# A change to a kernel

A Trainium2 kernel in raw Bass. Each change is traced through the code before it is run; then its result is given, and at the end why.

## The inputs

From the reference program:

~~~python
D_MODEL = 1024
BATCH = 1
SEQ = 256
DEPTH = 2
HEAD_DIM = 64
D_MIX = D_MODEL
GROUP_W = D_MIX // 4
N_HEADS_A = GROUP_W // HEAD_DIM
N_HEADS_B = GROUP_W // HEAD_DIM
N_GROUPS_C = 4
N_GROUPS_D = 4
MOBA_BLOCK = 256
MOBA_TOPK = 3
QBLOCK = 128
ROPE_THETA = 500000.0
ROPE_DIM = HEAD_DIM // 4
SGU_CHUNK = 128
POOL_WINDOWS = (2, 4, 8, 16)
D_FF = 2816
CONV_WIDTH = 3
DN_ALPHA = (2 * DEPTH) ** 0.25
DN_BETA = (8 * DEPTH) ** -0.25
LN_EPS = 1e-5
IN_SIZES = (GROUP_W, GROUP_W, GROUP_W, GROUP_W, GROUP_W, GROUP_W, N_HEADS_B, GROUP_W, GROUP_W, GROUP_W)
IN_SPLITS = tuple(int(s) for s in np.cumsum(IN_SIZES)[:-1])
N_IN = int(sum(IN_SIZES))
CHUNK = 64
DN_HEADS = 8
DN_DK = 128
DN_DV = 128
DN_WIDTH = DN_HEADS * DN_DK
CONV_K = 4
SA_HEADS = 8
SA_HD = 128
SA_WIDTH = SA_HEADS * SA_HD
IDX_HEADS = 8
IDX_HD = 64
TOPK_MAX = 256
Q_BLOCK = 128
XA_HEADS = 4
XA_HD = 256
XA_WIDTH = XA_HEADS * XA_HD
N_MEM = 256
ROPE_DIV = 4
D_FF_2 = ((8 * D_MODEL // 3 + 255) // 256) * 256
def setup_inputs(seed=0):
    out = dict(first_inputs(seed))
    for name, value in second_inputs(seed + 1).items():
        if name != "x":
            out[name + "_2"] = value
    return out
def setup_inputs(seed=0):
    import zlib
    import numpy as np
    out = dict(_drawn_inputs(seed))
    spreads = {}
    factors = {'b_forget': 33.104,
     'sgu_ln_g': 3.576,
     'sgu_ln_b': 5.495,
     'norm_mem_2': 8.0,
     'dn_norm_2': 14.483,
     'norm_final_2': 8.074,
     'norm_ffn_2': 5.857}
    for name, (base, spread) in spreads.items():
        noise = np.random.default_rng([zlib.crc32(name.encode()), seed]).standard_normal(out[name].shape)
        drawn = base * np.exp(spread * noise) if base else spread * noise
        out[name] = __import__('jax').numpy.asarray(drawn.astype(out[name].dtype))
    for name, factor in factors.items():
        out[name] = (out[name] * factor).astype(out[name].dtype)
    return out
~~~

## The kernel

This version passes the check below. Parts that the changes do not touch are left out, as marked.

~~~python
from contextlib import ExitStack
import numpy as np
import concourse.bass as bass
from concourse import mybir
F32 = mybir.dt.float32
F32R = mybir.dt.float32r
I32 = mybir.dt.int32
ALU = mybir.AluOpType
ACT = mybir.ActivationFunctionType
AX_X = mybir.AxisListType.X
P = 128
T = 256
# ... lines 13 to 15 left out
DEPTH = 2
# ... lines 17 to 21 left out
ALPHA = (2 * DEPTH) ** 0.25
# ... lines 23 to 31 left out
HALVES = 4
# ... lines 33 to 35 left out
    at, out = 0, {}
# ... lines 37 to 65 left out
    at = t[None, None, None, :]
# ... lines 67 to 123 left out
def lay_first(i):
    w_in, w_o, w_up, w_down = i["w_in"], i["w_o"], i["w_up"], i["w_down"]
    gate = np.zeros((DEPTH, D, P), np.float32)
# ... lines 127 to 140 left out
    par = np.zeros((DEPTH, P, NPC1), np.float32)
    def cols(name, a):
        par[:, :, PC1[name]] = a.reshape(DEPTH, -1, P).transpose(0, 2, 1)
    for name in ("ln1_g", "ln1_b", "ln2_g", "ln2_b", "conv_b", "pool_scale"):
        cols(name, i[name])
    cols("conv_w", i["conv_w"].reshape(DEPTH, -1))
    par[:, 0:4, PC1["b_forget"]] = i["b_forget"][:, :, None]
    par[:, :, PC1["sgu_wT"]] = i["sgu_w"].transpose(0, 3, 1, 2).reshape(DEPTH, P, -1)
    par[:, :, PC1["sgu_b"]] = np.repeat(i["sgu_b"].reshape(DEPTH, 2, 2, P).transpose(0, 2, 1, 3).reshape(DEPTH, 2, 256), 64, axis=1)
    par[:, :, PC1["pool_w"]] = i["pool_w"].reshape(DEPTH, 2, P, 64).transpose(0, 2, 1, 3).reshape(DEPTH, P, -1)
# ... lines 151 to 182 left out
    def at(self, name, *key):
        sem = self.handle(name)
        return sem, (self.known[(name, *key)] if self.known else 1)
class Area:
    def __init__(self, nc, start, end):
        self.nc, self.at, self.end = nc, start, end
# ... lines 189 to 209 left out
class Stream:
    def __init__(self, sig, raw, hi, lo, units):
        self.sig, self.raw, self.hi, self.lo, self.units = sig, raw, hi, lo, units
        self.sources, self.halves, self.ends, self.begun, self.hooks = [], [], {}, {}, {}
        for u in units:
# ... lines 215 to 221 left out
            for (engine, after), hook in u.hooks.items():
                self.hooks[engine, u.last + 1 + after] = hook
# ... lines 224 to 226 left out
    def by_tokens(self, last):
        first = last + 1 - HALVES
# ... lines 229 to 231 left out
        sig = self.sig
# ... lines 233 to 238 left out
    def high(self, act, h):
        if h >= len(self.halves):
            return
        sig = self.sig
        n, i, u, j = self.halves[h]
        act.wait_ge(*sig.at(f"loaded{n % RAWS}", n))
        if h >= HALVES:
            act.wait_ge(*sig.at("product", h - HALVES))
        act.activation(self.hi[:, h % HALVES, :], self.raw[:, n % RAWS, i * HW:(i + 1) * HW], ACT.Copy
                       ).then_inc(*sig.up("high", h))
    def low(self, pool, h):
        if h >= len(self.halves):
            return
        sig = self.sig
        n, i, u, j = self.halves[h]
        pool.wait_ge(*sig.at("high", h))
        pool.tensor_tensor(self.lo[:, h % HALVES, :], self.raw[:, n % RAWS, i * HW:(i + 1) * HW],
                           self.hi[:, h % HALVES, :].bitcast(F32), ALU.subtract).then_inc(*sig.up("low", h))
    def act(self, act, pos):
        for q in range(self.at_act, pos // 2 + 1):
            for h in (range(HALVES) if q == 0 else (q + HALVES - 1,)):
                self.high(act, h)
            if q in self.ends and self.ends[q].act is not None:
                self.ends[q].act(act)
        self.at_act = max(self.at_act, pos // 2 + 1)
    def pool(self, pool, pos):
        for q in range(self.at_pool, pos // 2 + 1):
            if q in self.begun and self.begun[q].early is not None:
                self.begun[q].early(pool)
            for h in (range(HALVES) if q == 0 else (q + HALVES - 1,)):
# ... lines 269 to 279 left out
    def pe(self, pe, pos):
        sig = self.sig
        for p in range(self.at_pe, min(pos, len(self.parts))):
# ... lines 283 to 291 left out
            hi, lo = self.hi[:, h % HALVES, :], self.lo[:, h % HALVES, :]
# ... lines 293 to 316 left out
            if part == 1:
                mm.then_inc(*sig.up("product", h))
        self.at_pe = max(self.at_pe, pos)
class Mixer1:
    def __init__(self, net, l):
        self.net, self.l = net, l
# ... lines 323 to 326 left out
        sig = net.sig
        def copied(name, dst, bank, unit):
            def act(act):
                act.wait_ge(*sig.at("product", unit().last))
                act.activation(dst, bank[:, :].rearrange("p (i t) -> p i t", i=2), ACT.Copy).then_inc(*sig.up("in_out", l, name))
            return act
        def gate(act):
            act.wait_ge(*sig.at("product", self.u["gate"].last))
            act.activation(self.bf[:, :], b4[0:4, 0:T], ACT.Copy).then_inc(*sig.up("in_out", l, "gate"))
        def gelu_cu(act):
            act.wait_ge(*sig.at("product", self.u["cu"].last))
            act.activation(self.cu[:, :, :], b7[:, :].rearrange("p (i t) -> p i t", i=2), ACT.Gelu
                           ).then_inc(*sig.up("in_out", l, "cu"))
        def cvdp(act):
            act.wait_ge(*sig.at("product", self.u["cvdp"].last))
# ... lines 342 to 345 left out
        def abv(act):
            act.wait_ge(*sig.at("product", self.u["abv"].last))
# ... lines 348 to 365 left out
        for n, (k, after) in enumerate(((4, "sgu"), (6, "pool"), (0, "A"), (2, "B"))):
            u[f"o{n}"] = Unit([(chunk(l, f"o{n}"), 2)], (n * 2, n == 3), [v[:, k:k + 2, :] for v in ys],
                              [net.y[:, tt * D:(tt + 1) * D] for tt in range(TT)],
                              [("y_low", l, after, 0), ("y_low", l, after, 1)], more=("o", l))
# ... lines 370 to 374 left out
        self.units = [u[n] for n in ("gate", "cvdp", "cu", "aq", "ak", "bq", "bk", "abv", "o0", "o1", "o2", "o3")]
        self.groups = [("A", 0, self.aqk, 0, 0), ("A", 1, self.aqk, 0, 0), ("B", 0, self.bqk, 2, 256), ("B", 1, self.bqk, 2, 256)]
    def at(self, half):
        return 2 * (self.u["gate"].first + half)
    def pe(self, pe):
        net, l, sig = self.net, self.l, self.net.sig
        K, main, m = net.K, net.main, net.mem1
# ... lines 382 to 495 left out
    def act(self, act):
        net, l, sig = self.net, self.l, self.net.sig
        main, m = net.main, net.mem1
# ... lines 499 to 523 left out
            act.wait_ge(*sig.at("par_loaded", 0))
        lf = m["lf"]
        act.wait_ge(*sig.at("absed", l))
        act.activation(lf[:, 2, :], lf[:, 1, :], ACT.Exp, scale=-1.0).then_inc(*sig.up("forget_exp", l))
        act.wait_ge(*sig.at("forget_exp", l))
        act.activation(lf[:, 2, :], lf[:, 2, :], ACT.Ln, bias=1.0).then_inc(*sig.up("logged", l))
        main.act(act, self.at(7))
        act.wait_ge(*sig.at("cv_var", l))
        act.activation(m["sd"][:, :], m["ms"][:, :], ACT.Sqrt).then_inc(*sig.up("cv_root", l))
        main.act(act, self.at(8))
        act.wait_ge(*sig.at("banded", l))
        act.activation(m["pooled"][:, :, :], net.pool_bank[:, :].rearrange("p (i t) -> p i t", i=2), ACT.Copy
                       ).then_inc(*sig.up("pooled", l))
        main.act(act, self.at(10))
        act.wait_ge(*sig.at("pool_mixed", l))
        if l:
            act.wait_ge(*sig.at("x_tok", "ln2", l - 1, 3))
        for i in range(2):
            act.activation(net.ys[0][:, 6 + i, :], net.pool_bank[:, i * 256:(i + 1) * 256], ACT.Copy,
                           scale=net.prm(l, "pool_scale")[:, i:i + 1]).then_inc(*sig.up("y_high", l, "pool", i))
        main.act(act, self.at(13))
        high("sgu", 0, net.ys[0][:, 4:6, :], m["sgu"][:, :, :], ("sgu_done", l))
        main.act(act, self.at(14))
        exponentials(0)
        main.act(act, self.at(16))
        exponentials(1)
        main.act(act, self.at(17))
        turned_copy(0)
        main.act(act, self.at(18))
        exponentials(2)
        main.act(act, self.at(19))
        turned_copy(1)
        exponentials(3)
        main.act(act, self.at(20))
        weighted_high(0)
        turned_copy(2)
        main.act(act, self.at(21))
        weighted_high(1)
        main.act(act, self.at(22))
        turned_copy(3)
# ... lines 564 to 570 stand in the diff
        main.pool(pool, self.at(4))
        pool.wait_ge(*sig.at("par_loaded", l))
        pool.affine_select(out=m["wT"][:, :, :], in_=net.prm(l, "sgu_wT").rearrange("p (g t) -> p g t", g=4),
                           compare_op=ALU.is_ge, fill=0.0, base=0, pattern=[[0, 4], [1, P]],
                           channel_multiplier=-1).then_inc(*sig.up("tril", l))
        main.pool(pool, self.at(27))
    def dve(self, dve):
        net, l, sig = self.net, self.l, self.net.sig
        K, main, m, prm = net.K, net.main, net.mem1, net.prm
        step = net.dve_chain.step
        lf = m["lf"]
        y, ab, lg = lf[:, 0, :], lf[:, 1, :], lf[:, 2, :]
        def weigh(g):
            name, qt, qk, y0, v0 = self.groups[g]
            nk = (qt + 1) * P
            sm = m["sm"][g][:, :, 0:nk]
            v = net.s1[g][:, 0:4 * nk].rearrange("p (h k) -> p h k", h=4)
            if name == "B":
                mask = m["forget"][:, qt, :, 0:nk]
            else:
                mask = K("causal").rearrange("p (q k) -> p q k", q=2)[:, qt:qt + 1, 0:nk].to_broadcast([P, 4, nk])
            dve.wait_ge(*sig.at("scored", l, g))
            if g >= 2:
                dve.wait_ge(*sig.at("turned", l, g - 2))
            dve.tensor_tensor(sm, v, mask, ALU.add).then_inc(*sig.up("masked", l, g))
            dve.wait_ge(*sig.at("masked", l, g))
            step(dve.tensor_reduce(m["mx"][:, g, :], sm, AX_X, ALU.max))
            dve.tensor_scalar(m["mx"][:, g, :], m["mx"][:, g, :], -0.125, None, ALU.mult).then_inc(*sig.up("shifted", l, g))
        def normalise(g):
            name, qt, qk, y0, v0 = self.groups[g]
            nk = (qt + 1) * P
            sm = m["sm"][g][:, :, 0:nk]
            dve.wait_ge(*sig.at("exped", l, g))
            step(dve.reciprocal(m["rc"][:, g, :], m["sum"][:, g, :]))
            dve.tensor_tensor(sm, sm, m["rc"][:, g, :].unsqueeze(2).to_broadcast([P, 4, nk]), ALU.mult
                              ).then_inc(*sig.up("normed", l, g))
        def rope(j):
            raw = self.aqk[:, 2 * j:2 * j + 2, :]
            dve.wait_ge(*sig.at("rotated", l, j))
            r = m["rope"][:, j, :, :]
# ... lines 611 to 684 left out
class Feed1:
    def __init__(self, net, l):
        self.net, self.l = net, l
        sig, chunk, m = net.sig, net.chunk1, net.mem1
# ... lines 689 to 691 left out
        self.units = []
        ready = net.norm_ready("ln1", l)
        def conv_unit(n, i, val):
# ... lines 695 to 700 left out
            def late(act, n):
# ... lines 702 to 708 left out
                else:
                    act.wait_ge(*sig.at("hid", l, i))
                    if i >= 3:
                        act.wait_ge(*sig.at("product", self.down[i - 3].last))
                    act.activation(net.hs1[0][:, 2 * (i % 3):2 * (i % 3) + 2, :], m["hid"][:, i % 2, :, :], ACT.Copy
                                   ).then_inc(*sig.up("hid_high", l, i))
            def act(act):
                act.wait_ge(*sig.at("product", u.last))
                if n >= 3:
                    act.wait_ge(*(sig.at("hid", l, (n - 3) // 2) if (n - 3) % 2 else sig.at("silu", l, (n - 3) // 2)))
                for j in range(2):
                    ins = act.activation(cb[:, j, :], view[:, j, :], ACT.Identity, scale=taps[:, 2, c0 + j:c0 + j + 1],
                                         bias=bias[:, c0 + j:c0 + j + 1])
                ins.then_inc(*sig.up("affine", l, n))
                if n:
                    late(act, n - 1)
                if n == 21:
                    late(act, n)
# ... lines 727 to 750 left out
                dve.tensor_tensor(net.hs1[1][:, 2 * (i % 3):2 * (i % 3) + 2, :], m["hid"][:, i % 2, :, :],
                                   net.hs1[0][:, 2 * (i % 3):2 * (i % 3) + 2, :].bitcast(F32), ALU.subtract
                                   ).then_inc(*sig.up("hid_low", l, i))
            return dve
        def state_low(dve, i):
            low(i)(dve)
        self.down = []
        for i in range(11):
            for val in (False, True):
                self.units.append(conv_unit(2 * i + val, i, val))
            if 0 < i < (11 if l < DEPTH - 1 else 9):
                self.units.append(self.add_down(i - 1))
        last = next(u for u in reversed(self.units) if u.layout == "features")
        for i in ((10,) if l < DEPTH - 1 else (8, 9, 10)):
            self.units.append(self.add_down(i))
        value = last.dve
        def last_low(dve):
            value(dve)
            state_low(dve, 10)
        last.dve = last_low
    def add_down(self, i):
        net, l = self.net, self.l
        u = Unit([(net.chunk1(l, f"down{i}"), 2)], (2 * i, i == 10), [v[:, 2 * (i % 3):2 * (i % 3) + 2, :] for v in net.hs1],
                 [net.y[:, tt * D:(tt + 1) * D] for tt in range(TT)],
                 [("hid_low", l, i)] + (list(net.down_need(l)) if i == 0 else []), more=("down", l))
        self.down.append(u)
        return u
    def end(self):
        return 2 * (self.units[-1].last + 1)
    def pe(self, pe):
        self.net.main.pe(pe, self.end())
    def after_unit(self, n):
        return 2 * (self.units[n].last + 1)
    def sp(self, sp):
        net, sig, m = self.net, self.net.sig, self.net.mem2
        return
    def act(self, act):
        net, sig, m, main = self.net, self.net.sig, self.net.mem2, self.net.main
        if self.l == DEPTH - 1:
            main.act(act, self.after_unit(16))
# ... lines 791 to 797 stand in the diff
            step = net.dve_chain.step
            magic = 1.5 * 2.0 ** 23
            c1 = 6.28125
            c2 = float((np.float32(2 * np.pi - c1).view(np.int32) // 4096 * 4096).astype(np.int32).view(np.float32))
            c3 = 2 * np.pi - c1 - c2
            pos, a, k, h = m["pos"][:, :], m["angle"][:, :, :], m["turns"][:, :, :], m["half_sine"][:, :, :]
            main.dve(dve, self.after_unit(4))
            dve.wait_ge(*sig.at("pos_loaded"))
            step(dve.tensor_copy(pos, m["turns"][:, 0, :].bitcast(I32)))
            for j in range(2):
                ins = dve.tensor_scalar(a[:, j, :], pos, net.K("freq")[:, j:j + 1], None, ALU.mult)
            step(ins)
            main.dve(dve, self.after_unit(7))
            step(dve.tensor_scalar(k, a, 1.0 / (2 * np.pi), magic, ALU.mult, ALU.add))
            step(dve.tensor_scalar(k, k, magic, None, ALU.subtract))
            main.dve(dve, self.after_unit(10))
            for c in (c1, c2):
                step(dve.scalar_tensor_tensor(a, k, -c, a, ALU.mult, ALU.add))
            main.dve(dve, self.after_unit(13))
            step(dve.scalar_tensor_tensor(a, k, -c3, a, ALU.mult, ALU.add))
            dve.tensor_scalar(a, a, 3.1415925, -3.1415925, ALU.min, ALU.max).then_inc(*sig.up("reduced"))
            main.dve(dve, self.after_unit(19))
            dve.wait_ge(*sig.at("sined", 1))
            step(dve.tensor_tensor(h, h, h, ALU.mult))
            main.dve(dve, self.after_unit(22))
            step(dve.tensor_scalar(net.tables[:, 0:2, :], h, -2.0, 1.0, ALU.mult, ALU.add))
        main.dve(dve, self.end())
    def pool(self, pool):
        self.net.main.pool(pool, self.end())
class Norm1:
    def __init__(self, net, key, l, y, after):
        self.net, self.key, self.l, self.y, self.after = net, key, l, y, after
        self.tb = [net.bank[i] for i in range(4)]
        self.more = ("o" if key == "ln1" else "down", l)
    def end(self):
        return 2 * (self.after().last + 1)
    def pe(self, pe):
        net, sig, k_l = self.net, self.net.sig, (self.key, self.l)
        net.main.pe(pe, self.end())
        net.repeat(pe, self.tb[3], 14)
        for tt in range(TT):
            if tt:
                net.repeat(pe, net.bank[4], 7)
            for k in range(KD):
                if k % 4 == 0:
                    pe.wait_ge(*(sig.at("xn", *k_l, k // 4) if tt else sig.at("xn_act", *k_l, k // 4)))
                mm = pe.transpose(self.tb[k // 2][:, (k % 2) * T + tt * P:(k % 2) * T + (tt + 1) * P],
                                  net.xn[:, tt, k * P:(k + 1) * P], net.K("ident"))
                if tt == 1 and k % 2:
                    mm.then_inc(*sig.up("turned_x", *k_l, k // 2))
    def act(self, act):
        net, sig, k_l = self.net, self.net.sig, (self.key, self.l)
        net.main.act(act, self.end() - 6)
        act.preload_act_table_set("sqrt_and_others")
        net.main.act(act, self.end() - 2)
        gain, bias = (net.prm(self.l, f"{self.key}_{n}") for n in "gb")
        for tt in range(TT):
            act.wait_ge(*sig.at("var", *k_l, tt))
# ... lines 856 to 861 stand in the diff
                                   ).then_inc(*sig.up("xn_act", *k_l, half))
        for i in range(4):
            act.wait_ge(*sig.at("turned_x", *k_l, i))
            for j in range(2):
                k = 2 * i + j
                ins = act.activation(net.x[:, k, :], self.tb[i][:, j * T:(j + 1) * T], ACT.Identity, scale=gain[:, k:k + 1],
                                     bias=bias[:, k:k + 1])
            ins.then_inc(*sig.up("xt", *k_l, i))
        net.main.act(act, self.end())
    def dve(self, dve):
        net, sig, k_l = self.net, self.net.sig, (self.key, self.l)
        step = net.dve_chain.step
        def residual(tt, half):
            c = slice(half * HALF, (half + 1) * HALF)
            if tt == TT - 1 and half == 1:
                dve.wait_ge(*sig.at("product", self.after().last))
            else:
                dve.wait_ge(*sig.at("summed", self.more, tt, half))
            if tt == half == 0:
                dve.wait_ge(*(sig.at("x_tok", *self.before(), 3) if self.key == "ln2" or self.l else sig.at("x_tok_loaded")))
            step(dve.scalar_tensor_tensor(net.xtok[:, tt, c], net.xtok[:, tt, c], ALPHA,
                                          self.y[:, tt * D + half * HALF:tt * D + (half + 1) * HALF], ALU.mult, ALU.add))
        def statistics(tt, half):
            step(dve.bn_stats(net.bn[:, tt, half, :], net.xtok[:, tt, half * HALF:(half + 1) * HALF]))
        def variance(tt):
            dve.bn_aggr(net.mv[:, tt, :], net.bn[:, tt, :, :]).then_inc(*sig.up("var", *k_l, tt))
        def inverse(tt):
            dve.wait_ge(*sig.at("var", *k_l, tt))
            dve.wait_ge(*sig.at("root", *k_l, tt))
            step(dve.reciprocal(net.rs[:, tt:tt + 1], net.sd[:, tt:tt + 1]))
        net.main.dve(dve, self.end())
        residual(0, 0)
        statistics(0, 0)
        residual(0, 1)
        statistics(0, 1)
        variance(0)
        residual(1, 0)
        inverse(0)
        dve.scalar_tensor_tensor(net.ms[:, 0:1], net.mv[:, 0, 0:1], -1.0, net.rs[:, 0:1], ALU.mult, ALU.mult
                                 ).then_inc(*sig.up("inverse", *k_l))
# ... lines 902 to 921 left out
        net, sig, k_l = self.net, self.net.sig, (self.key, self.l)
# ... lines 923 to 934 left out
    def sp(self, sp):
        net, sig = self.net, self.net.sig
        if self.key == "ln1" and self.l == DEPTH - 1:
            net.main.send(sp, net.main.halves[self.after().last][0] + 1)
# ... lines 939 to 941 left out
        net.main.send(sp, net.main.halves[self.after().last][0] + 1 + (12 if self.key == "ln1" else 9))
# ... lines 943 to 957 left out
class Norm2:
    def __init__(self, net, key, l, after, more):
        self.net, self.key, self.l, self.after, self.more = net, key, l, after, more
        self.tb = [net.bank[i] for i in range(4)]
        self.gain = net.prm2(l, key)
    def end(self):
        return 2 * (self.after().last + 1)
    def pe(self, pe):
        net, sig, k_l = self.net, self.net.sig, (self.key, self.l)
# ... lines 967 to 976 left out
    def act(self, act):
        net, sig, k_l = self.net, self.net.sig, (self.key, self.l)
        net.main.act(act, self.end() - 6)
        act.preload_act_table_set("sqrt_and_others")
        net.main.act(act, self.end() - 2)
        for tt in range(TT):
            act.wait_ge(*sig.at("x_new", *k_l, tt, 1))
            act.activation(net.xn2[:, tt, :], net.xtok[:, tt, :], ACT.Square, accum_out=net.ms[:, tt:tt + 1]
                           ).then_inc(*sig.up("x_squared", *k_l, tt))
            act.wait_ge(*sig.at("x_squared", *k_l, tt))
            act.activation(net.sd[:, tt:tt + 1], net.ms[:, tt:tt + 1], ACT.Sqrt, scale=1.0 / D, bias=net.K("eps")
                           ).then_inc(*sig.up("root", *k_l, tt))
        act.wait_ge(*sig.at("inverse", *k_l))
        act.activation(net.xn2[:, 1, HALF:D], net.xtok[:, 1, HALF:D], ACT.Copy, scale=net.rs[:, 1:2]).then_inc(*sig.up("xn_act", *k_l))
        for i in range(4):
            act.wait_ge(*sig.at("turned_x", *k_l, i))
            for j in range(2):
                k = 2 * i + j
                ins = act.activation(net.xs[0][:, k, :], self.tb[i][:, j * T:(j + 1) * T], ACT.Copy,
                                     scale=self.gain[:, k:k + 1])
            ins.then_inc(*sig.up("x_turned_high", *k_l, i))
        net.main.act(act, self.end())
    def dve(self, dve):
        net, sig, k_l = self.net, self.net.sig, (self.key, self.l)
        net.main.dve(dve, self.end())
        for tt in range(TT):
            for half in range(2):
                c = slice(half * HALF, (half + 1) * HALF)
                if tt == TT - 1 and half == 1:
                    dve.wait_ge(*sig.at("product", self.after().last))
# ... lines 1007 to 1035 left out
class Border:
    def __init__(self, net, after):
        self.net, self.after = net, after
        self.tb = [[net.bank[4 * tt + i] for i in range(4)] for tt in range(TT)]
        self.gain = net.prm2(0, "norm_mix")
        self.first, self.second = ("ln2", DEPTH - 1), ("norm_mix", 0)
    def end(self):
        return 2 * (self.after().last + 1)
    def pe(self, pe):
        net, sig = self.net, self.net.sig
# ... lines 1046 to 1059 left out
    def act(self, act):
        net, sig, main = self.net, self.net.sig, self.net.main
        def root_first(tt):
            act.wait_ge(*sig.at("var", *self.first, tt))
            act.activation(net.sd[:, tt:tt + 1], net.mv[:, tt, 1:2], ACT.Sqrt, bias=net.K("ln_eps")
                           ).then_inc(*sig.up("root", *self.first, tt))
        def squares(tt):
            for half in range(2):
                c = slice(half * HALF, (half + 1) * HALF)
                act.wait_ge(*sig.at("x_new", *self.second, tt, half))
                act.activation(net.xn2[:, tt, c], net.xtok[:, tt, c], ACT.Square, accum_out=net.bn[:, tt, half, 0:1]
                               ).then_inc(*sig.up("x_squared", *self.second, tt, half))
        def root(tt):
            act.wait_ge(*sig.at("square", *self.second, tt))
            act.activation(net.ms[:, tt:tt + 1], net.ms[:, tt:tt + 1], ACT.Sqrt, scale=1.0 / D, bias=net.K("eps")
                           ).then_inc(*sig.up("root", *self.second, tt))
        def high(tt, i):
            act.wait_ge(*sig.at("turned_x", *self.second, tt, i))
            for j in range(2):
                k = 2 * i + j
                ins = act.activation(net.xs[0][:, k, tt * P:(tt + 1) * P], self.tb[tt][i][:, j * P:(j + 1) * P], ACT.Copy,
                                     scale=self.gain[:, k:k + 1])
            ins.then_inc(*sig.up("x_turned_high", *self.second, tt, i))
        main.act(act, self.end() - 6)
        act.preload_act_table_set("sqrt_and_others")
        root_first(0)
        act.wait_ge(*sig.at("x_new", *self.second, 0, 0))
        main.act(act, self.end() - 4)
        squares(0)
        root(0)
        root_first(1)
        act.wait_ge(*sig.at("inverse", *self.second))
        for half in range(2):
            c = slice(half * HALF, (half + 1) * HALF)
            act.activation(net.xn2[:, 0, c], net.xtok[:, 0, c], ACT.Copy, scale=net.rs[:, 0:1]
                           ).then_inc(*sig.up("xn_act", *self.second, 0, half))
        act.wait_ge(*sig.at("par2_loaded"))
        for i in range(2):
            high(0, i)
        squares(1)
        root(1)
        for tt, i in ((0, 2), (0, 3), (1, 0), (1, 1), (1, 2), (1, 3)):
            high(tt, i)
        main.act(act, self.end())
    def dve(self, dve):
        net, sig = self.net, self.net.sig
        step = net.dve_chain.step
        rows = net.ln_rows["ln2"]
        def statistics(tt, half):
            c = slice(half * HALF, (half + 1) * HALF)
            if tt == TT - 1 and half == 1:
                dve.wait_ge(*sig.at("product", self.after().last))
            else:
                dve.wait_ge(*sig.at("summed", ("down", DEPTH - 1), tt, half))
            if tt == half == 0:
                dve.wait_ge(*sig.at("x_tok", "ln1", DEPTH - 1, 3))
# ... lines 1116 to 1121 left out
        def normed(tt):
            if tt == 0:
                dve.wait_ge(*sig.at("ln_rows_ln2", DEPTH - 1))
# ... lines 1125 to 1175 left out
    def sp(self, sp):
        self.net.main.send(sp, self.net.main.halves[self.after().last][0] + 1 + 5)
class Final:
    def __init__(self, net, after, more):
        self.net, self.after, self.more = net, after, more
    def end(self):
        return 2 * (self.after().last + 1)
    def pe(self, pe):
        self.net.main.pe(pe, self.end())
    def act(self, act):
        net, sig, main = self.net, self.net.sig, self.net.main
        main.act(act, self.end() - 6)
        act.preload_act_table_set("sqrt_and_others")
        for tt in range(TT):
            for half in range(2):
                c = slice(half * HALF, (half + 1) * HALF)
                act.wait_ge(*sig.at("x_new", tt, half))
                act.activation(net.xn2[:, tt, c], net.xtok[:, tt, c], ACT.Square, accum_out=net.bn[:, tt, half, 0:1]
                               ).then_inc(*sig.up("x_squared", tt, half))
            act.wait_ge(*sig.at("square", tt))
            act.activation(net.sd[:, tt:tt + 1], net.ms[:, tt:tt + 1], ACT.Sqrt, scale=1.0 / D, bias=net.K("eps")
                           ).then_inc(*sig.up("root", "final", tt))
            if tt == 0:
                main.act(act, self.end())
    def dve(self, dve):
        net, sig = self.net, self.net.sig
        step = net.dve_chain.step
        net.main.dve(dve, self.end())
        for tt in range(TT):
            for half in range(2):
                c = slice(half * HALF, (half + 1) * HALF)
                if tt == TT - 1 and half == 1:
                    dve.wait_ge(*sig.at("product", self.after().last))
# ... lines 1209 to 1226 left out
    def sp(self, sp):
        net, sig = self.net, self.net.sig
        net.main.send(sp, len(net.main.sources))
        sp.wait_ge(*sig.at("turned_x", "norm_ffn", DEPTH - 1, 3))
# ... lines 1231 to 1237 left out
class Feed2:
    def __init__(self, net, l):
        self.net, self.l = net, l
        sig, chunk, m = net.sig, net.chunk2, net.mem2
        ready = net.norm_ready("norm_ffn", l)
        self.units, self.down = [], []
        def high(act, i):
            act.wait_ge(*sig.at("hid", "second", l, i))
            if i >= 3:
                act.wait_ge(*sig.at("product", self.down[i - 3].last))
# ... lines 1248 to 1254 left out
        def gate_unit(i):
            bank = net.bank[(2 * i) % 4]
            def act(act):
                act.wait_ge(*sig.at("product", u.last))
                if i >= 2:
                    act.wait_ge(*sig.at("hid", "second", l, i - 2))
                act.activation(m["gates"][:, i % 2, :, :], bank[:, :].rearrange("p (i t) -> p i t", i=2), ACT.Silu
                               ).then_inc(*sig.up("silu", "second", l, i))
                if i:
                    high(act, i - 1)
            def dve(dve):
                if i:
                    low(dve, i - 1)
            u = Unit([(chunk(l, f"fin{i}"), 2)], "features", net.xs, bank,
                     [("silu", "second", l, i - 2)] if i >= 2 else [], ready=ready if i == 0 else None, act=act, dve=dve)
            return u
        def value_unit(i):
            bank = net.bank[(2 * i + 1) % 4]
            def act(act):
                if i == 10:
                    high(act, i)
            def dve(dve):
                dve.wait_ge(*sig.at("product", u.last))
                dve.wait_ge(*sig.at("silu", "second", l, i))
                if i >= 2:
                    dve.wait_ge(*sig.at("hid_low", "second", l, i - 2))
                dve.tensor_tensor(m["hid"][:, i % 2, :, :], m["gates"][:, i % 2, :, :],
                                  bank[:, :].rearrange("p (i t) -> p i t", i=2), ALU.mult).then_inc(*sig.up("hid", "second", l, i))
                if i == 10:
                    low(dve, i)
            u = Unit([(chunk(l, f"fval{i}"), 2)], "features", net.xs, bank,
                     [("hid", "second", l, i - 2)] if i >= 2 else [], act=act, dve=dve)
            return u
        for i in range(11):
            self.units += [gate_unit(i), value_unit(i)]
            if 0 < i < (11 if l < DEPTH - 1 else 9):
                self.units.append(self.add_down(i - 1))
        for i in ((10,) if l < DEPTH - 1 else (8, 9, 10)):
            self.units.append(self.add_down(i))
    def add_down(self, i):
        net, l = self.net, self.l
        u = Unit([(net.chunk2(l, f"fout{i}"), 2)], (2 * i, i == 10), [v[:, 2 * (i % 3):2 * (i % 3) + 2, :] for v in net.hs2],
                 [net.y[:, tt * D:(tt + 1) * D] for tt in range(TT)], [("hid_low", "second", l, i)], more=("fout", l))
        self.down.append(u)
        return u
    def end(self):
        return 2 * (self.units[-1].last + 1)
# ... lines 1302 to 1308 stand in the diff
        self.net.main.pool(pool, self.end())
class Mixer2:
    def __init__(self, net, l):
        self.net, self.l = net, l
        sig, chunk, m = net.sig, net.chunk2, net.mem2
        xs, bank = net.xs, net.bank
        u = self.u = {}
        self.order, released = [], {}
        taps = net.prm2(l, "conv_w").rearrange("p (j c) -> p j c", j=4)
        self.conv = []
        def add(name, layout, x, banks_used, release, act=None, dve=None, parts=None, **more):
            need = [released[b] for b in banks_used if b in released]
            out = bank[banks_used[0]] if layout == "features" else [bank[b][:, :] for b in banks_used]
            u[name] = Unit([(chunk(l, n), 2) for n in (parts or [name])], layout, x, out, need, act=act, dve=dve, **more)
            for b in banks_used:
                released[b] = release
            self.order.append(name)
        def two(b):
            return bank[b][:, :].rearrange("p (i t) -> p i t", i=2)
        def rows(act):
            act.wait_ge(*sig.at("product", u["sm"].last))
            for n in range(3):
                act.activation(m["small"][:, n, :], bank[4][32 * n:32 * n + 8, 0:T], ACT.Copy)
            act.activation(m["ik"][:, :], bank[4][:, T:2 * T], ACT.Copy).then_inc(*sig.up("in_out2", l, "sm"))
        add("sm", "features", xs, [4], ("in_out2", l, "sm"), act=rows, ready=net.norm_ready("norm_mix", l))
        def silu(act, c):
            name, hf, dst = self.conv[c]
            act.wait_ge(*sig.at("tapped2", l, c))
            act.activation(dst, m["cb"][:, c % 2, :, :], ACT.Silu).then_inc(*sig.up("silu2", l, c))
            if name[0] in "qk":
                j = 2 * "qk".index(name[0]) + int(name[1]) % 2
                act.wait_ge(*sig.at("silu2", l, c))
                if hf:
                    act.wait_ge(*sig.at("unit_key", l, 0, j))
                act.activation(m["keys"][:, j, :, :], dst, ACT.Square).then_inc(*sig.up("squared", l, hf, j))
        def conv_unit(name, hf, b, before):
            c, n = len(self.conv), int(name[1])
            dst = m["set"][hf]["qkv".index(name[0])][:, 2 * (n % 2):2 * (n % 2) + 2, :]
            self.conv.append((name, hf, dst))
            c0 = 8 * "qkv".index(name[0]) + 2 * n
            cb = m["cb"][:, c % 2, :, :]
            def act(act):
                act.wait_ge(*sig.at("product", u[name].last))
                if c >= 2:
                    act.wait_ge(*sig.at("silu2", l, c - 2))
                for j in range(2):
                    ins = act.activation(cb[:, j, :], two(b)[:, j, :], ACT.Copy, scale=taps[:, 3, c0 + j:c0 + j + 1])
                ins.then_inc(*sig.up("affine2", l, c))
                if before is not None:
                    silu(act, before)
# ... lines 1359 to 1369 left out
        def z_unit(name, hf, b, before):
            n = int(name[1])
            dst = m["set"][hf][3][:, 2 * (n % 2):2 * (n % 2) + 2, :]
            def act(act):
                act.wait_ge(*sig.at("product", u[name].last))
                act.activation(dst, two(b), ACT.Silu).then_inc(*sig.up("in_out2", l, name))
                if before is not None:
                    silu(act, before)
            add(name, "features", xs, [b], ("in_out2", l, name), act=act)
        b, before = 5, None
# ... lines 1380 to 1387 left out
        def plain(name, dst, b, x=xs, rope=None):
            def act(act):
                act.wait_ge(*sig.at("product", u[name].last))
                act.activation(dst, two(b), ACT.Copy).then_inc(*sig.up("in_out2", l, name))
# ... lines 1392 to 1394 left out
        def token_unit(name, dst, bs, x):
            def act(act):
                act.wait_ge(*sig.at("product", u[name].last))
                for tt in range(TT):
                    ins = act.activation(dst[:, tt, :], bank[bs[tt]][:, :], ACT.Copy)
                ins.then_inc(*sig.up("in_out2", l, name))
            add(name, "tokens", x, bs, ("in_out2", l, name), act=act, parts=[name + "0", name + "1"])
        cs, sn = net.tables[:, 0:2, :], net.tables[:, 2:4, :]
        def across_unit(name, dst, b, j):
            cos, sin = (v[:, 0, :].unsqueeze(1).to_broadcast([P, 2, T]) for v in (cs, sn))
            def dve(dve):
                r = m["rope_across"]
                dve.wait_ge(*sig.at("product", u[name].last))
# ... lines 1408 to 1426 left out
        def gate_unit(k, n, b):
            name = f"gl{k}{n}"
            def act(act):
                act.wait_ge(*sig.at("product", u[name].last))
                if 4 * k + n >= 2:
                    q = 4 * k + n - 2
                    act.wait_ge(*sig.at("merged", l, q // 4, q % 4))
                elif n == 0:
                    act.wait_ge(*sig.at("half_bias", l))
                for i in range(2):
                    at = 8 * k + 2 * n + i
                    ins = act.activation(m["gate"][:, n % 2, i, :], two(b)[:, i, :], ACT.Tanh, scale=0.5,
                                         bias=m["half_bias"][:, at:at + 1])
                ins.then_inc(*sig.up("gated", l, k, n))
                if k == 2 and n:
                    merged_high(act, n - 1)
# ... lines 1443 to 1452 left out
        def branch_unit(k, n, b):
            name = f"wb{k}{n}"
            def act(act):
                if k == 2 and n == 3:
                    merged_high(act, 3)
            def dve(dve):
                acc, gate = m["acc"][:, 2 * n:2 * n + 2, :], m["gate"][:, n % 2, :, :]
                dve.wait_ge(*sig.at("product", u[name].last))
# ... lines 1461 to 1499 left out
        self.units = [u[n] for n in self.order]
        self.steps = [self.places(0, 32), self.places(1, 79)]
    def sp(self, sp):
        net, l, sig, m = self.net, self.l, self.net.sig, self.net.mem2
# ... lines 1504 to 1511 left out
        at, out = start, {}
# ... lines 1513 to 1516 left out
    def at(self, half):
        return 2 * (self.u["sm"].first + half)
# ... lines 1519 to 1521 left out
        net, l, sig, m = self.net, self.l, self.net.sig, self.net.mem2
# ... lines 1523 to 1532 left out
        net, l, sig, m = self.net, self.l, self.net.sig, self.net.mem2
# ... lines 1534 to 1542 left out
    def pe(self, pe):
        net, l, sig = self.net, self.l, self.net.sig
        K, main, m, bank = net.K, net.main, net.mem2, net.bank
# ... lines 1546 to 1615 left out
        main.pe(pe, 2 * (self.units[-1].last + 1))
    def prepare_pe(self, pe, hf):
        net, l, sig = self.net, self.l, self.net.sig
        K, main, m, bank = net.K, net.main, net.mem2, net.bank
# ... lines 1620 to 1680 left out
        net, l, sig = self.net, self.l, self.net.sig
        K, main, m, bank = net.K, net.main, net.mem2, net.bank
# ... lines 1683 to 1724 left out
        net, l, sig = self.net, self.l, self.net.sig
        K, main, m, bank = net.K, net.main, net.mem2, net.bank
# ... lines 1727 to 1767 left out
        net, l, sig, m = self.net, self.l, self.net.sig, self.net.mem2
# ... lines 1769 to 1782 left out
        net, l, sig, m = self.net, self.l, self.net.sig, self.net.mem2
# ... lines 1784 to 1795 left out
        net, l, sig, m = self.net, self.l, self.net.sig, self.net.mem2
# ... lines 1797 to 1804 left out
        net, l, sig, m = self.net, self.l, self.net.sig, self.net.mem2
# ... lines 1806 to 1815 left out
        net, l, sig, m = self.net, self.l, self.net.sig, self.net.mem2
# ... lines 1817 to 1824 left out
        net, l, sig, m = self.net, self.l, self.net.sig, self.net.mem2
# ... lines 1826 to 1832 left out
        net, l, sig, m = self.net, self.l, self.net.sig, self.net.mem2
# ... lines 1834 to 1843 left out
    def act(self, act):
        net, l, sig = self.net, self.l, self.net.sig
        K, main, m, bank = net.K, net.main, net.mem2, net.bank
# ... lines 1847 to 1877 left out
        main.act(act, self.at(69))
        self.turned_copy(act, 0)
        self.turned_copy(act, 1)
        main.act(act, self.at(71))
        self.weighted_high(act, 0)
        self.weighted_high(act, 1)
        main.act(act, self.at(75))
        self.exponentials(act, 2)
        self.exponentials(act, 3)
        main.act(act, self.at(78))
        self.turned_copy(act, 2)
        main.act(act, self.at(79))
        self.turned_copy(act, 3)
        main.act(act, self.at(80))
        self.weighted_high(act, 2)
        act.preload_act_table_set("natural_log_exp_and_others")
        for tt in range(TT):
            act.wait_ge(*sig.at("mem_var", l, tt))
            act.activation(m["mem_rs"][:, tt:tt + 1], m["mem_ms"][:, tt:tt + 1], ACT.Ln, bias=K("eps")
                           ).then_inc(*sig.up("mem_log", l, tt))
            act.wait_ge(*sig.at("mem_log", l, tt))
            act.activation(m["mem_rs"][:, tt:tt + 1], m["mem_rs"][:, tt:tt + 1], ACT.Exp, scale=-0.5
                           ).then_inc(*sig.up("mem_root", l, tt))
        main.act(act, self.at(81))
        self.weighted_high(act, 3)
        main.act(act, self.at(83))
        gain = net.prm2(l, "norm_mem")
        for i in range(4):
            act.wait_ge(*sig.at("mem_turned", l, i))
            for k in (2 * i, 2 * i + 1):
                ins = act.activation(m["mn"][0][:, k, :], bank[i][:, (k % 2) * T:(k % 2 + 1) * T], ACT.Copy, scale=gain[:, k:k + 1])
            ins.then_inc(*sig.up("mem_high", l, i))
        main.act(act, self.at(96))
        self.exponentials(act, 4)
        self.exponentials(act, 5)
        main.act(act, self.at(99))
        self.turned_copy(act, 4)
        main.act(act, self.at(100))
        self.turned_copy(act, 5)
        main.act(act, self.at(104))
# ... lines 1918 to 1924 stand in the diff
        h = m["half"]
        main.act(act, self.step_at(hf, "k0"))
        act.wait_ge(*sig.at("diffed", l, hf))
        act.activation(h["e"][:, :, :], h["e"][:, :, :], ACT.Exp).then_inc(*sig.up("decay_made", l, hf))
        for g in range(2):
            main.act(act, self.step_at(hf, f"lower{g}"))
            act.wait_ge(*sig.at("begun_turned", l, hf, g))
            act.activation(h["t"][:, 4 * g:4 * g + 4, :], bank[g][:, 0:T].rearrange("p (n i) -> p n i", n=4), ACT.Copy
                           ).then_inc(*sig.up("t_begun", l, hf, g))
        main.act(act, self.step_at(hf, "solved"))
        act.wait_ge(*sig.at("w_solved", l, hf))
        for c in range(2):
            act.activation(h["w"][:, :, c * CH:(c + 1) * CH], bank[2 + c][:, :].rearrange("p (n i) -> p n i", n=NP), ACT.Copy
                           ).then_inc(*sig.up("w_kept", l, hf, c))
        for c in range(NCH):
            tt, r = c // 2, slice((c % 2) * CH, (c % 2 + 1) * CH)
            if hf == 0:
                main.act(act, self.step_at(hf, f"w{c}"))
                act.preload_act_table_set("natural_log_exp_and_others")
                key_log(1, c, 3)
            main.act(act, self.step_at(hf, f"o{c}"))
            act.wait_ge(*sig.at("o_done", l, hf, c))
            act.activation(h["o"][r, tt * 4:tt * 4 + 4, :], bank[1][r, :].rearrange("p (h d) -> p h d", h=4), ACT.Copy
                           ).then_inc(*sig.up("o_kept", l, hf, c))
            if c % 2:
                act.wait_ge(*sig.at("o_kept", l, hf, c))
                act.activation(h["sq"][:, 4 * tt:4 * tt + 4, :], h["o"][:, 4 * tt:4 * tt + 4, :], ACT.Square
                               ).then_inc(*sig.up("o_squared", l, hf, tt))
        act.preload_act_table_set("natural_log_exp_and_others")
        for tt in range(TT):
            pr = slice(4 * tt, 4 * tt + 4)
            act.wait_ge(*sig.at("o_mean", l, hf, tt))
            act.activation(m["o_ms"][:, pr], m["o_ms"][:, pr], ACT.Ln, scale=1.0 / P, bias=K("eps")
                           ).then_inc(*sig.up("o_log", l, hf, tt))
            act.wait_ge(*sig.at("o_log", l, hf, tt))
            act.activation(m["o_ms"][:, pr], m["o_ms"][:, pr], ACT.Exp, scale=-0.5).then_inc(*sig.up("o_root", l, hf, tt))
        for tt in range(TT):
            main.act(act, self.step_at(hf, f"tail{tt}"))
            act.wait_ge(*sig.at("o_dn", l, hf, tt))
            act.activation(m["o"][0][0][:, 4 * hf:4 * hf + 4, tt * P:(tt + 1) * P], h["ot"][:, tt, :, :], ACT.Copy
                           ).then_inc(*sig.up("o_high", l, 0, hf, tt))
    def index_act(self, act, qt):
        net, l, sig, m = self.net, self.l, self.net.sig, self.net.mem2
# ... lines 1968 to 1976 left out
        net, l, sig, m = self.net, self.l, self.net.sig, self.net.mem2
# ... lines 1978 to 1985 left out
        net, l, sig, m = self.net, self.l, self.net.sig, self.net.mem2
# ... lines 1987 to 1992 left out
        net, m = self.net, self.net.mem2
# ... lines 1994 to 2000 left out
        l, sig = self.l, self.net.sig
# ... lines 2002 to 2005 left out
        l, sig = self.l, self.net.sig
# ... lines 2007 to 2009 left out
    def pool(self, pool):
        self.net.main.pool(pool, 2 * (self.units[-1].last + 1))
    def dve(self, dve):
        net, l, sig = self.net, self.l, self.net.sig
        K, main, m, bank = net.K, net.main, net.mem2, net.bank
# ... lines 2015 to 2107 left out
        main.dve(dve, 2 * (self.units[-1].last + 1))
    def prepare_dve(self, dve, hf, unit_key):
        net, l, sig = self.net, self.l, self.net.sig
        K, main, m, bank = net.K, net.main, net.mem2, net.bank
# ... lines 2112 to 2153 left out
            dve.tensor_tensor(h["at"][:, pr, :], squares(tt), h["e"][:, pr, :], ALU.mult).then_inc(*sig.up("at_made", l, hf, tt))
# ... lines 2155 to 2170 left out
        net, l, sig = self.net, self.l, self.net.sig
        K, main, m, bank = net.K, net.main, net.mem2, net.bank
# ... lines 2173 to 2198 left out
        net, l, sig = self.net, self.l, self.net.sig
        K, main, m, bank = net.K, net.main, net.mem2, net.bank
# ... lines 2201 to 2245 left out
        net, l, sig, m = self.net, self.l, self.net.sig, self.net.mem2
# ... lines 2247 to 2258 left out
        net, l, sig, m = self.net, self.l, self.net.sig, self.net.mem2
# ... lines 2260 to 2270 left out
        net, l, sig, m = self.net, self.l, self.net.sig, self.net.mem2
# ... lines 2272 to 2283 left out
        net, l, sig, m = self.net, self.l, self.net.sig, self.net.mem2
# ... lines 2285 to 2289 left out
class Net:
    def __init__(self, nc, ctx, a, out, known):
        self.nc, self.a, self.out = nc, a, out
        self.sig = sig = Signals(nc, ctx, known)
# ... lines 2294 to 2298 left out
        hi, lo = area.take("w_hi", [P, HALVES, HW], F32R), area.take("w_lo", [P, HALVES, HW], F32R)
        self.par2 = area.take("par2_sb", [P, DEPTH, NPC2])
# ... lines 2301 to 2307 left out
        self.stages, units = [], []
        for l in range(DEPTH):
            mix = Mixer1(self, l)
            self.stages += [mix, Norm1(self, "ln1", l, self.y, lambda mix=mix: mix.units[-1])]
            feed = Feed1(self, l)
            before = lambda feed=feed: feed.units[-1]
            self.stages += [feed, Norm1(self, "ln2", l, self.y, before) if l < DEPTH - 1 else Border(self, before)]
            units += mix.units + feed.units
        for l in range(DEPTH):
# ... lines 2317 to 2319 left out
            self.stages += [mix, Norm2(self, "norm_ffn", l, lambda mix=mix: mix.units[-1], ("out", l))]
            feed = Feed2(self, l)
            self.stages.append(feed)
            before = lambda feed=feed: feed.units[-1]
            units += mix.units + feed.units
        self.stages.append(Final(self, before, ("fout", DEPTH - 1)))
        self.main = Stream(sig, raw, hi, lo, units)
        for s in self.stages:
            if isinstance(s, (Border, Final)):
                self.main.by_tokens(s.after().last)
# ... lines 2330 to 2332 left out
    def first_memory(self, area):
# ... lines 2334 to 2339 left out
        self.par = area.take("par1_sb", [P, DEPTH, NPC1])
        self.ln_rows = {n: area.take(f"{n}_rows", [P, 2, D]) for n in ("ln1", "ln2")}
        self.mem1 = m = {}
        m["rows"] = area.take("rows1_sb", [P, DEPTH, 512])
# ... lines 2344 to 2381 left out
        def place(name, at, shape, dt=F32):
# ... lines 2383 to 2464 left out
    def run(self):
        nc, sig, a, main, const = self.nc, self.sig, self.a, self.main, self.const
        xT = self.xn[:, :, :].rearrange("p t (k c) -> p (t k) c", c=T)
        with nc.Block() as block:
            @block.sync
            def _(sp):
# ... lines 2471 to 2476 left out
                sp.dma_start(self.mem1["rows"][:, :, :], a["rows1"].rearrange("(o l) n -> o l n", o=1).to_broadcast([P, DEPTH, 512])
# ... lines 2478 to 2522 left out
        net = Net(nc, ctx, a, out_dram, known)
        net.run()
        return net.sig.value
def lay_second(i):
    w = i["w_in_2"]
    at = dict(zip("dq dk dv dz db da sq sk sv iq ik iw xq gl".split(),
                  np.cumsum([0, D, D, D, D, 8, 8, D, D, D, 512, 64, 8, D]).tolist()))
    small = np.zeros((DEPTH, D, 256), np.float32)
# ... lines 2531 to 2562 left out
    par = np.zeros((DEPTH, P, NPC2), np.float32)
    for name in ("norm_mix", "norm_mem", "norm_ffn", "b_gate", "conv_w", "dn_norm"):
        par[:, :, PC2[name]] = i[name + "_2"].reshape(DEPTH, -1, P).transpose(0, 2, 1)
# ... lines 2566 to 2585 left out
~~~

## The check

Each version is built for the chip and then run in the instruction-level simulator with its race detector on. The run must end, and the outputs must be finite and agree with the reference within bounds. A version can fail by a data race, a semaphore race, a deadlock, NaN or inf, wrong values, a read of memory that it has not written, or a refusal by the build. The simulator fills memory that was never written with NaN and refuses most reads of bytes that still belong to an earlier tile.

## Change 1, to the kernel above

~~~diff
--- before.py
+++ after.py
@@ -564,7 +564,6 @@
         weighted_high(2)
         main.act(act, self.at(24))
         weighted_high(3)
-        main.act(act, self.at(27))
     def pool(self, pool):
         net, l, sig = self.net, self.l, self.net.sig
         main, m = net.main, net.mem1
@@ -791,7 +790,7 @@
             act.wait_ge(*sig.at("reduced"))
             act.activation(net.tables[:, 2:4, :], m["angle"][:, :, :], ACT.Sin).then_inc(*sig.up("sined", 0))
             act.activation(m["half_sine"][:, :, :], m["angle"][:, :, :], ACT.Sin, scale=0.5).then_inc(*sig.up("sined", 1))
-        main.act(act, self.end() - (2 * HALVES if self.l == DEPTH - 1 else 0))
+        main.act(act, self.end() - 2 * HALVES)
     def dve(self, dve):
         net, sig, m, main = self.net, self.net.sig, self.net.mem2, self.net.main
         if self.l == DEPTH - 1:
@@ -856,6 +855,7 @@
             act.activation(net.sd[:, tt:tt + 1], net.mv[:, tt, 1:2], ACT.Sqrt, bias=net.K("ln_eps")).then_inc(*sig.up("root", *k_l, tt))
             if tt == 0:
                 act.wait_ge(*sig.at("inverse", *k_l))
+                act.wait_ge(*sig.at("product", self.after().last))
                 for half in range(2):
                     c = slice(half * HALF, (half + 1) * HALF)
                     act.activation(net.xn[:, 0, c], net.xtok[:, 0, c], ACT.Identity, scale=net.rs[:, 0:1], bias=net.ms[:, 0:1]
@@ -1302,7 +1302,7 @@
     def pe(self, pe):
         self.net.main.pe(pe, self.end())
     def act(self, act):
-        self.net.main.act(act, self.end() - (2 * HALVES if self.l == DEPTH - 1 else 0))
+        self.net.main.act(act, self.end() - 2 * HALVES)
     def dve(self, dve):
         self.net.main.dve(dve, self.end())
     def pool(self, pool):
@@ -1918,7 +1918,7 @@
         self.weighted_high(act, 4)
         main.act(act, self.at(105))
         self.weighted_high(act, 5)
-        main.act(act, 2 * (self.units[-1].last + 1))
+        main.act(act, 2 * (self.units[-1].last + 1) - 2 * HALVES)
     def chain_act(self, act, hf, key_log):
         net, l, sig = self.net, self.l, self.net.sig
         K, main, m, bank = net.K, net.main, net.mem2, net.bank
~~~

### Trace

1. The hunks, in order.
 - Mixer1.act loses its closing `main.act(act, self.at(27))`.
 - Feed1.act ends at `self.end() - 2 * HALVES` in every layer, not only the last.
 - Norm1.act gains a wait on `product` of the preceding stage's last half, before it writes `net.xn[:, 0, c]`.
 - Feed2.act gets the same shortening as Feed1.
 - Mixer2.act ends 8 positions earlier.
 No buffer, shape or bank is added. The signals involved are `high`, `low`, `product` and `xn_act`.

2. What a position means: `Stream.act` runs `range(self.at_act, pos // 2 + 1)` and calls `high(q + HALVES - 1)`. With L the last half of a stage, `end()` = 2(L+1) reaches q = L+1 and issues high up to L+4. `end() - 8` reaches q = L-3 and high up to L. `at_act` is kept by `max`, so skipped trips are made up by the next call, in the same order. None is lost or repeated.

3. Mixer1. Does PE still get every half it needs? The names in `self.units` and the removed 27 fit halves 0 to 26, with o3 last. `main.act(act, self.at(24))` already issues high 24 to 27, so L = 26 is covered. `weighted_high(3)` still follows. Then Norm1 runs `end() - 6` (q = 24, nothing new) and `end() - 2` (q = 25, 26, high 28 and 29, waiting for products 24 and 25). The last call, `net.main.act(act, self.end())`, issues high 30 after the turned copies.

4. Feed1, layer 0. Could a nonlinear drain land after `preload_act_table_set("sqrt_and_others")`? The tail is conv 20, conv 21, down 9, down 10. At two halves per unit, conv 21 ends at L-4. Its drain falls at q = L-3 if drains are keyed at `u.last + 1`, as the hooks are. The line filling `ends` is left out. `end() - 8` covers q = L-3, including `late(act, n)` for n = 21, and the down units are built with no `act`. So the SiLU work precedes the preload, and down 10's `hid_low` has its source.

5. The added wait. `act.wait_ge(*sig.at("product", self.after().last))` needs high(L), already issued, and low(L), which Pool makes from it. PE reaches it through `net.main.pe(pe, self.end())` before any transpose of this norm. No cycle forms. The old high(L+4) waited for `product` of L before the norm; that implicit order is gone, and this wait restores it for `xn`. Later writes to `net.x` follow `turned_x`, which PE signals after its products.

6. Pool. Mixer1.pool and Feed1.pool run to their end, hence to low(L+4), which waits for `high` of L+4. That now comes at the very end of the norm on ACT. Does ACT's norm need Pool before then? Besides the weight stream's own waits and the `product` wait of step 5, ACT waits on `var`, `root` inputs, `inverse` and `turned_x`. DVE makes `var` and `inverse`. The producer of `xn` for tt = 1 lies in lines left out, as does Norm1's Pool work; no printed line puts it on Pool. Border already runs with the same delayed high and a Pool advanced to the feed's end. No printed line closes a cycle.

7. Feed2 and Mixer2 into Norm2. Norm2 makes the calls `end() - 6`, `end() - 2` and `end()`. Feed2's value 10 ends at L-4, so its `high(act, i)` is in the shortened call under the same keying. Mixer2's `weighted_high(act, 5)` is before its final call; the printed gate and branch drains precede the output unit, whose exact half count is left out.

8. Norm2 gets no added wait. Square on tt = 0 writes `net.xn2[:, 0, :]` after `x_new`, possibly before `product` of L. Does xn2 overlap an operand of the last products? Final writes the same xn2 after only `end() - 6` while downs 9 and 10 can still be reading their two `hs2` slots, so an overlap with what they still read would already race there. For Mixer2's last operand the placement lines are left out. `xs[0]` is written only after `turned_x`, hence after the products.

9. Slots. high(h) waits for `product` of h-4 before overwriting `hi[:, h % 4]`, wherever it is issued. The semaphores keep one incrementing engine and the same order, so no wait gains a rival increment. SP can only see L+4's raw slot freed later; its limits are in lines left out.

10. Forecast. Deferred trips are all recovered, and every half the norm needs is issued beforehand. The riskiest access is the earlier write to normalised buffers. For `xn` the new `product` wait closes it; for `xn2` after Mixer2 the layout is unseen, which leaves a modest race risk, and Pool order in Norm1 a small deadlock risk. A pass is expected.

Verdict before the run: it passes the check (chance of passing: 78 in 100).

### Result

The version passed the check. It also gave the right result on a Trainium2 chip.

## Why change 1 passed

A near version failed with a data race:

~~~text
RaceCondition: Single-core race (core 0)
WRITE(xn_65) without proper synchronization with prior op READ(y_hi_64) which is PE instruction #545, but this WRITE is only synchronized with PE instructions through #543.
Prior Instruction I-1466 :  PE Matmult out=[dt.float32@y_set+1536:[[2048, 128], [1, 512]]] in=[dt.float32r@w_lo_55_set+2560:[[4096, 128], [1, 512]], dt.float32r@y_hi_64_set+896:[[2048, 128], [1, 128]]] start_tensor_calc=False stop_tensor_calc=False tile_size=(128, 128) tile_position=(0, 0) 
[cut]
~~~

From that version to this one:

~~~diff
--- before.py
+++ after.py
@@ -856,4 +856,5 @@
             if tt == 0:
                 act.wait_ge(*sig.at("inverse", *k_l))
+                act.wait_ge(*sig.at("product", self.after().last))
                 for half in range(2):
                     c = slice(half * HALF, (half + 1) * HALF)
~~~

The easiest break was the earlier write of `net.xn[:, 0, c]` on ACT. The near version's message shows a write to `xn_65` that is not ordered after PE #545, which reads `y_hi_64` and writes `y_set+1536`. `xn_65` and `y_hi_64` therefore share memory; their placement is in lines left out. The matmul belongs to the last half of Mixer1: offset 896 in rows of 2048 is chunk 3 from token 128 on, the second of the two chunks that `o3` takes, and `y_set+1536` is the second half of the columns for tt = 1.

Before the change, Mixer1.act ended with `main.act(act, self.at(27))`. With the last half at 26, that call issued `high` of half 30, and `high` does `act.wait_ge(*sig.at("product", h - HALVES))`, so ACT had waited for product 26. Without the call, Norm1's `net.main.act(act, self.end() - 2)` stops at `high` of half 29, which waits only for product 25. `inverse` does not cover the last product either: DVE signals it after `residual(1, 0)` and before `residual(1, 1)`, the one that waits for `product` of the last half.

The one line between the versions, `act.wait_ge(*sig.at("product", self.after().last))`, puts that order back before both `xn` writes. It cannot stall: `high` of the last half is issued before the norm, and PE runs to `self.end()` before its transposes. The deciding rule, that a write must be ordered after the last read of shared bytes, comes from the message; the waits come from the code.

The trace in hindsight. Step 5 decided it: the new wait restores the order that `high(L+4)` gave by waiting for `product` of L. It did not name the overlap with `y_hi`, which only the message shows.

One step is false. Step 3 says `main.act(act, self.at(24))` "already issues high 24 to 27"; `main.act(act, self.at(22))` had already reached 25, so this call issues at most 26 and 27. Half 26 is still covered.

Step 4 guessed how `ends` is keyed. Steps 6 to 9 leaned on left-out Norm1 Pool work, the `xn2` and `hs2` placement and the SP limits. The pass settles these for the simulator: no deadlock, and no race on `xn2`.

To carry over. When a call that runs a weight stream ahead is moved past a later stage's writes, check which product wait inside it had ordered those writes after the last matmul reading shared memory, and that an explicit wait replaces it.
